# A change to a kernel

A Trainium2 kernel in Tile. Each change is traced through the code before it is run; then its result is given, and at the end why.

## The inputs

From the reference program:

~~~python
D_MODEL = 1024
BATCH = 1
SEQ = 256
DEPTH = 1
HEAD_DIM = 64
FOX_HEADS = 8
FOX_WIDTH = FOX_HEADS * HEAD_DIM
DIFF_HEADS = 4
DIFF_QK_WIDTH = DIFF_HEADS * 2 * HEAD_DIM
DIFF_V_DIM = 2 * HEAD_DIM
DIFF_V_WIDTH = DIFF_HEADS * DIFF_V_DIM
IN_WIDTH = 3 * FOX_WIDTH + FOX_HEADS + 2 * DIFF_QK_WIDTH + DIFF_V_WIDTH + 2 * D_MODEL
MEM_LEN = 256
CROSS_HEADS = 4
CROSS_WIDTH = CROSS_HEADS * HEAD_DIM
N_GROUPS = 4
EXPERTS_PER_GROUP = 8
N_EXPERTS = N_GROUPS * EXPERTS_PER_GROUP
TOP_K = 2
D_FF_EXPERT = 512
MOE_BLOCK = 256
Q_BLOCK = 128
ROPE_THETA = 10000.0
NORM_EPS = 1e-6
SUBLN_EPS = 1e-5
FGATE_BIAS_INIT = 3.0
DEPTH_2 = 2
CTX_LEN = 256
GRID_W = 64
N_MOD = 9
D_FF = 2816
EPS = 1e-6
A_HEADS = 4
A_HEAD_DIM = 128
A_WIDTH = A_HEADS * A_HEAD_DIM
MLSTM_CHUNK = 128
CONV_W = 3
B_GROUPS = 4
B_GROUP_DIM = 128
B_WIDTH = B_GROUPS * B_GROUP_DIM
SGU_CHUNK = 128
EVEN_IN = 4 * A_WIDTH + 4 * A_HEADS + 2 * B_WIDTH
EVEN_MIX = A_WIDTH + B_WIDTH
C_HEADS = 16
C_KV_HEADS = 4
def setup_inputs(seed=0):
    out = dict(first_inputs(seed))
    for name, value in second_inputs(seed + 1).items():
        if name != "x":
            out[name + "_2"] = value
    return out
def setup_inputs(seed=0):
    import zlib
    import numpy as np
    out = dict(_drawn_inputs(seed))
    spreads = {}
    factors = {'lambda_k1': 8.0,
     'lambda_q2': 8.0,
     'g_diff_sub': 3.488,
     'g_cross': 8.0,
     'g_mem': 8.0,
     'b_group': 32.344,
     'b_expert': 46.104,
     'g_final': 2.71,
     'mlstm_norm_2': 28.962,
     'sgu_norm_2': 23.516,
     'sgu_b_2': 11.827,
     'attn_sink_2': 200.0,
     'g_ffn': 8.0,
     'odd_w_out_2': 2.967}
    for name, (base, spread) in spreads.items():
        noise = np.random.default_rng([zlib.crc32(name.encode()), seed]).standard_normal(out[name].shape)
        drawn = base * np.exp(spread * noise) if base else spread * noise
        out[name] = __import__('jax').numpy.asarray(drawn.astype(out[name].dtype))
    for name, factor in factors.items():
        out[name] = (out[name] * factor).astype(out[name].dtype)
    return out
~~~

## The kernel

This version passes the check below. Parts that the changes do not touch are left out, as marked.

~~~python
import itertools
import math
from contextlib import ExitStack
import numpy as np
import concourse.bass as bass
import concourse.tile as tile
from concourse import mybir
from concourse._compat import with_exitstack
F32 = mybir.dt.float32
F32R = mybir.dt.float32r
BF16 = mybir.dt.bfloat16
I32 = mybir.dt.int32
AF = mybir.ActivationFunctionType
OP = mybir.AluOpType
AX = mybir.AxisListType
PSUM = bass.MemoryType.PSUM
D = 1024
KC = 8
T = 256
NEG = -1.0e30
BIG = 3.0e38
C_IDENT, C_UINC, C_ONES, C_LINC, C_USTR = 0, 128, 256, 384, 512
C_FOLD, C_IOTA, C_DIV4, C_MOD4 = 640, 672, 928, 960
C_PCOL, C_PM32, C_INVF, C_SGN, C_REV, C_SEL, C_N = 992, 993, 994, 995, 996, 1124, 1132
X_LOW, X_UP, X_ROPE, X_AX = 0, 1, 2, 3
ADA_TAGS = ("raw", "k4", "raw", "xh", "k4", "raw", "xl", "k4")
LOW = dict(f=(0, 1), b=(1, 1))
HALVES = (slice(0, 64), slice(64, 128))
ROUNDS = [list(range(4 * r, min(4 * r + 4, 22))) for r in range(6)]
class X2:
    def __init__(self, h, l):
        self.h, self.l = h, l
class Eng:
    def __init__(self, K, real, key):
        self.K, self.real, self.key = K, real, key
    def __getattr__(self, name):
        f = getattr(self.real, name)
        def call(*args, **kw):
            K = self.K
            if K.stream is not None:
                K.tc.cur_priority = K.stream.priority()
            r = f(*args, **kw)
            K.link(self.key, r)
            return r
        return call
class Engines:
    def __init__(self, K, nc):
        for key in ("tensor", "vector", "scalar", "gpsimd", "sync"):
            setattr(self, key, Eng(K, getattr(nc, key), key))
class Stream:
    def __init__(self, K, es, name, bufs, ps_bufs, unit):
        self.K, self.name, self.bufs = K, name, bufs
        self.pool = es.enter_context(K.tc.tile_pool(name=name, bufs=1))
        self.pp = es.enter_context(K.tc.tile_pool(name=name + "p", bufs=ps_bufs, space=PSUM))
        self.n = self.ada = self.lows = 0
        self.sq = None
        self.pool_low = LOW.get(name)
        self.unit = unit
        self.chain, self.side = {}, {}
        self.seg(0, 1)
    def seg(self, start, slope):
        self.start, self.slope, self.done = start, slope, 0.0
    def priority(self):
        return self.K.p0 + 10000000 + int(1000 * (self.start + self.slope * self.done))
    def low(self, nc):
        self.lows += 1
        return nc.gpsimd if self.pool_low and self.lows % self.pool_low[1] < self.pool_low[0] else nc.vector
    def t(self, tag, shape, dt=F32):
        self.n += 1
        return self.pool.tile(shape, dt, tag=tag, bufs=self.bufs[tag], name=f"{self.name}{tag}{self.n}")
    def ps(self, shape, dt=F32):
        self.n += 1
        return self.pp.tile(shape, dt, tag="ps", name=f"{self.name}ps{self.n}")
class Kern:
    def __init__(self, tc, I, dbg=None):
        self.tc, self.real, self.I, self.dbg = tc, tc.nc, I, dbg
        self.nc = Engines(self, tc.nc)
        self.cur = self.stream = None
        self.p0 = tc.cur_priority
        self.after = {}
    def link(self, key, r):
        if self.cur is None:
            return
        for prev in (self.cur.get(key), self.after.pop(key, None)):
            if prev is None:
                continue
            self.tc.add_manual_dep(
                r.ins, prev, mybir.DependencyInfo(mybir.DependencyClass.NoSync, mybir.DependencyReason.DATA),
                reason="stream order")
        self.cur[key] = r.ins.name
    def mm(self, out, lhsT, rhs, start, stop, **kw):
        self.nc.tensor.matmul(out, lhsT, rhs, start=start, stop=stop, **kw)
        if self.stream is not None:
            n = 1
            for d in rhs.shape[1:]:
                n *= d
            passes = 4 if rhs.dtype == F32 else 1
            self.stream.done += n * passes / 2400 * (min(out.shape[0], 128) / 128 if out.shape[0] == 32 else 1)
    def mm3(self, out, ah, al, bh, bl, start, stop):
        self.mm(out, ah, bh, start, False)
        self.mm(out, ah, bl, False, False)
        self.mm(out, al, bh, False, stop)
    def load(self, S, src):
        raw = S.t("raw", [128, S.unit])
        self.nc.sync.dma_start(raw, src)
        return raw
    def pair(self, S, src):
        if S.unit == 2048:
            raw = self.load(S, src)
            return raw[:, :1024], raw[:, 1024:]
        return [self.load(S, src[:, i * 1024:(i + 1) * 1024]) for i in range(2)]
    def misc(self, S, tag, shape, src, dt=F32):
        t = S.t(tag, shape, dt)
        self.real.gpsimd.dma_start(t, src)
        return t
    def split(self, S, src, n):
        keep, self.cur = self.cur, (S.side if self.cur is not None else None)
        h = S.t("sph", [128, n], F32R)
        l = S.t("spl", [128, n], F32R)
        self.nc.scalar.activation(h, src, AF.Copy)
        S.low(self.nc).tensor_tensor(l, src, h.bitcast(F32), op=OP.subtract)
        self.cur = keep
        return h, l
    def split_to(self, h, l, src, scale=None):
        nc = self.nc
        if scale is None:
            nc.scalar.activation(h, src, AF.Copy)
            nc.vector.tensor_tensor(l, src, h.bitcast(F32), op=OP.subtract)
        else:
            nc.scalar.activation(h, src, AF.Copy, scale=scale)
            nc.vector.scalar_tensor_tensor(l, src, scale, h.bitcast(F32), op0=OP.mult, op1=OP.subtract)
    def proj_f(self, S, raw, nk, X, out, k0=0, start=True, stop=True):
        for a in range(0, nk, 4):
            m = min(4, nk - a)
            h, l = self.split(S, raw[:, a * 128:(a + m) * 128], m * 128)
            for i in range(m):
                k = a + i
                self.mm3(out, h[:, i * 128:(i + 1) * 128], l[:, i * 128:(i + 1) * 128],
                         X.h[k0 + k], X.l[k0 + k], start and k == 0, stop and k == nk - 1)
    def proj_t(self, S, srcs, X, n, out2):
        k = 0
        for raw in (r for src in srcs for r in self.pair(S, src)):
            for a in range(0, 1024, 512):
                h, l = self.split(S, raw[:, a:a + 512], 512)
                for i in range(512 // n):
                    hs, ls = h[:, i * n:(i + 1) * n], l[:, i * n:(i + 1) * n]
                    for b in range(2):
                        s = slice(b * 128, (b + 1) * 128)
                        self.mm3(out2[b], X.h[k][:, s], X.l[k][:, s], hs, ls, k == 0, k == KC - 1)
                    k += 1
    def newton(self, S, src, n, scale, eps):
        nc = self.nc
        v, y, t = S.t("c", [128, n]), S.t("c", [128, n]), S.t("c", [128, n])
        nc.vector.tensor_scalar(v, src, scale, eps, op0=OP.mult, op1=OP.add)
        nc.vector.tensor_scalar(t.bitcast(I32), v.bitcast(I32), 1, None, op0=OP.arith_shift_right)
        nc.vector.tensor_scalar(y.bitcast(I32), t.bitcast(I32), -1.0, float(0x5F3759DF), op0=OP.mult, op1=OP.add)
        u = None
        if n == 2:
            u = S.t("c", [128, n])
            nc.vector.tensor_scalar(u, src, -0.5 * scale, -0.5 * eps, op0=OP.mult, op1=OP.add)
        for _ in range(3):
            if n == 2:
                for i in range(2):
                    nc.vector.scalar_tensor_tensor(t[:, i:i + 1], y[:, i:i + 1], u[:, i:i + 1], y[:, i:i + 1],
                                                   op0=OP.mult, op1=OP.mult)
            else:
                nc.vector.scalar_tensor_tensor(t, y, -0.5, y, op0=OP.mult, op1=OP.mult)
                nc.vector.tensor_tensor(t, t, v, op=OP.mult)
            nc.vector.scalar_tensor_tensor(y, t, 1.5, y, op0=OP.add, op1=OP.mult)
        return y
    def bcast(self, S, cols, n, out):
        d = S.t("k2" if n > 2 else "k1", [128, n, 128])
        self.nc.vector.tensor_tensor(d, self.ident[:, None, :].to_broadcast([128, n, 128]),
                                     cols[:, :, None].to_broadcast([128, n, 128]), op=OP.mult)
        self.mm(out, self.ones, d.rearrange("p a b -> p (a b)"), True, True)
    def sumsq_f(self, S, chunks, out):
        last = len(chunks) - 1
        for c, ap in enumerate(chunks):
            sq = S.t("k1", [128, T])
            self.nc.scalar.activation(sq, ap, AF.Square)
            for b in range(2):
                self.mm(out[:, b:b + 1], sq[:, b * 128:(b + 1) * 128], self.ones[:, 0:1],
                        c == 0 and b == 0, c == last, skip_group_check=True)
    def squares(self, S, res, d):
        nc = self.nc
        for e in [d - 2] * (d > 0) + [d] * (d == 6):
            sq = S.t("k2", [128, 2, T])
            if e == 6:
                for i in range(2):
                    nc.scalar.activation(sq[:, i], res[:, e + i], AF.Square)
                S.sq = [S.sq[:, 0], sq[:, 0], sq[:, 1]]
                continue
            nc.scalar.activation(sq, res[:, e:e + 2], AF.Square)
            if e == 0:
                S.sq = sq
            elif e == 2:
                nc.gpsimd.tensor_tensor(S.sq, S.sq, sq, op=OP.add)
            else:
                nc.vector.tensor_tensor(S.sq, S.sq, sq, op=OP.add)
                nc.vector.tensor_tensor(S.sq[:, 0], S.sq[:, 0], S.sq[:, 1], op=OP.add)
    def rstd_bcast(self, S, chunks, eps):
        st = S.ps([128, 512])
        if S.sq is not None:
            for i, sq in enumerate(S.sq):
                for b in range(2):
                    self.mm(st[:, b:b + 1], sq[:, b * 128:(b + 1) * 128], self.ones[:, 0:1], i == 0 and b == 0, i == 2,
                            skip_group_check=True)
            S.sq = None
        else:
            self.sumsq_f(S, chunks, st)
        r = self.newton(S, st[:, 0:2], 2, 1.0 / (128 * len(chunks)), eps)
        bc = S.ps([128, 512])
        self.bcast(S, r, 2, bc[:, :T])
        return bc[:, :T]
    def head_rstd(self, S, y, eps):
        st = S.ps([128, 512])
        for c in range(4):
            sq = S.t("k1", [128, T])
            self.nc.scalar.activation(sq, y[:, c], AF.Square)
            for b in range(2):
                self.mm(st[:, 2 * c + b:2 * c + b + 1], sq[:, b * 128:(b + 1) * 128], self.ones[:, 0:1], True, True)
        return self.newton(S, st[:, 0:8], 8, 1.0 / 128, eps)
    def head_bcast(self, S, rstd):
        for u in range(2):
            bc = S.ps([128, 512])
            self.bcast(S, rstd[:, 4 * u:4 * u + 4], 4, bc)
            for i in range(2):
                yield bc[:, i * T:(i + 1) * T]
    def split_all(self, S, chunks, scale=None):
        xh = S.t("xh", [128, KC, T], F32R)
        xl = S.t("xl", [128, KC, T], F32R)
        for c in range(KC):
            self.split_to(xh[:, c], xl[:, c], chunks[c], scale)
        return X2([xh[:, c] for c in range(KC)], [xl[:, c] for c in range(KC)])
    def out_proj(self, S, src, X, res, gate):
        nc = self.nc
        for u in range(4):
            raw = self.pair(S, src[u])
            p = S.ps([128, 2, T])
            for i in range(2):
                self.proj_f(S, raw[i], KC, X, p[:, i])
            if gate is None:
                nc.vector.tensor_tensor(res[:, 2 * u:2 * u + 2], res[:, 2 * u:2 * u + 2], p, op=OP.add)
            else:
                self.update(res, p, gate, 2 * u)
            self.squares(S, res, 2 * u)
    def update(self, res, p, gate, d):
        for i in range(2):
            self.nc.vector.scalar_tensor_tensor(res[:, d + i], p[:, i], gate[:, d + i:d + i + 1], res[:, d + i],
                                                op0=OP.mult, op1=OP.add)
    def norm(self, S, res, g, shift=None, eps=1e-6, tag=None):
        nc = self.nc
        bc = self.rstd_bcast(S, res, eps)
        if tag is None:
            xh, xl = S.t("xh", [128, KC, T], F32R), S.t("xl", [128, KC, T], F32R)
            X = X2([xh[:, c] for c in range(KC)], [xl[:, c] for c in range(KC)])
        else:
            hh, ll = ([S.t(tag, [128, 4, T], F32R) for _ in range(2)] for _ in range(2))
            X = X2([hh[c // 4][:, c % 4] for c in range(KC)], [ll[c // 4][:, c % 4] for c in range(KC)])
# ... lines 260 to 273 left out
    def gated(self, S, src, n, out=None):
        nc = self.nc
        tag = "k1" if n <= 256 else "k2"
        t = S.t(tag, [128, n])
        nc.scalar.activation(t, src, AF.Tanh, scale=0.5)
        a = out if out is not None else S.t(tag, [128, n])
        nc.vector.scalar_tensor_tensor(a, t, 1.0, src, op0=OP.add, op1=OP.mult)
        return a
    def ffn(self, S, res, X, l, j, gate, other=()):
        nc = self.nc
        w_in, w_out = self.I["ffn_in"], self.I["ffn_out"]
        hh, hl = {}, {}
        tiles = {}
        def gate_up(f):
            raw = self.pair(S, w_in[l, j, f])
            if f == 0:
                p = [S.ps([128, 512])[:, :T] for _ in range(2)]
                for k0 in range(0, KC, 4):
                    w = [self.split(S, raw[s][:, k0 * 128:(k0 + 4) * 128], 512) for s in range(2)]
                    for k in range(4):
                        for s in range(2):
                            q = slice(k * 128, (k + 1) * 128)
                            self.mm3(p[s], w[s][0][:, q], w[s][1][:, q], X.h[k0 + k], X.l[k0 + k],
                                     k0 + k == 0, k0 + k == KC - 1)
            else:
                p = S.ps([128, 2, T])
                p = [p[:, 0], p[:, 1]]
                for s in range(2):
                    self.proj_f(S, raw[s], KC, X, p[s])
            a = self.gated(S, p[0], T)
            h = S.t("k1", [128, T])
            nc.vector.scalar_tensor_tensor(h, a, 0.5, p[1], op0=OP.mult, op1=OP.mult)
            if f % 2 == 0:
                tiles[f // 2] = S.t("k4", [128, 2, 2, T], F32R)
            th = tiles[f // 2]
            hh[f], hl[f] = th[:, f % 2, 0], th[:, f % 2, 1]
            self.split_to(hh[f], hl[f], h)
        def down(r):
            fs = ROUNDS[r]
            n = len(fs)
            p = None
            for u in range(n // 2):
                raw = self.pair(S, w_out[l, j, 2 * r + u])
                for a in range(4):
                    wh, wl = self.split(S, raw[a // 2][:, (a % 2) * 512:(a % 2) * 512 + 512], 512)
                    for dd in range(4 // n):
                        d = (u * 4 + a) * 4 // n + dd
                        if d % 2 == 0:
                            p = S.ps([128, 2, T])
                        for i, f in enumerate(fs):
                            q = slice((dd * n + i) * 128, (dd * n + i + 1) * 128)
                            self.mm3(p[:, d % 2], wh[:, q], wl[:, q], hh[f], hl[f], i == 0, i == n - 1)
                        if d % 2 == 1:
                            self.update(res, p, gate, d - 1)
                            if r == len(ROUNDS) - 1:
                                self.squares(S, res, d - 1)
        done = 0
        for r, fs in enumerate(ROUNDS):
            ahead = fs[-1] + 2 if r < len(ROUNDS) - 2 else 22
            while done < ahead:
                gate_up(done)
                done += 1
                for _ in itertools.islice(other, 2):
                    pass
            down(r)
    def mods_col(self, l, m, r):
        return self.mods[:, l, m, r, :]
    def ada(self, S, l, ms, tags):
        nc = self.nc
        for m in ms:
            p = S.ps([128, 512])
            for k in range(KC):
                tag = tags[S.ada % len(tags)]
                S.ada += 1
                raw = S.t(tag, [128, 1024])
# ... lines 349 to 359 left out
            if m in (1, 4, 7):
                nc.vector.tensor_scalar(out, out, 1.0, None, op0=OP.add)
            elif m in (2, 8):
                nc.vector.tensor_scalar(out, out, 0.5, None, op0=OP.mult)
            yield
    def logsig(self, S, z, shape):
        nc = self.nc
        def tile():
            t = S.t("c", [128, 16])
            if len(shape) == 2:
                return t.rearrange("p (a b) -> p a b", b=shape[1])
            return t.rearrange("p (a b c) -> p a b c", b=shape[1], c=shape[2])
        e, r, t2, q = (tile() for _ in range(4))
        nc.scalar.activation(e, z, AF.Abs)
        nc.scalar.activation(e, e, AF.Exp, scale=-1.0)
# ... lines 375 to 381 left out
        nc.vector.scalar_tensor_tensor(q, q, 1.0, e, op0=OP.add, op1=OP.mult)
        nc.vector.tensor_scalar(r, z, 0.0, None, op0=OP.min)
        nc.vector.scalar_tensor_tensor(r, q, -2.0, r, op0=OP.mult, op1=OP.add)
        return r
    def gates(self, S, src, n, X, bias, out):
        w = self.misc(S, "wg", [128, KC * n], src)
        h, l = S.t("wg", [128, KC * n], F32R), S.t("wg", [128, KC * n], F32R)
        self.split_to(h, l, w)
        p = S.ps([128, 512])
        for b in range(2):
            t = slice(b * 128, (b + 1) * 128)
            for k in range(KC):
                q = slice(k * n, (k + 1) * n)
                self.mm3(p[:, b * n:(b + 1) * n], X.h[k][:, t], X.l[k][:, t], h[:, q], l[:, q], k == 0, k == KC - 1)
        self.nc.vector.tensor_tensor(out, p[:, 0:2 * n].rearrange("p (b n) -> p b n", b=2),
                                     bias[:, None, :].to_broadcast([128, 2, n]), op=OP.add)
    def doubled(self, S):
        t = S.t("c72", [128, 2, 72])
        self.nc.vector.memset(t, 0.0)
        return t, t[:, :, 0:8], t[:, :, 64:72]
    def rows_hl(self, p, R):
        self.nc.scalar.activation(R, p, AF.Copy)
        self.nc.vector.tensor_tensor(R[64:72], p[64:72], R[64:72].bitcast(F32), op=OP.subtract)
    def softmax(self, S, ps, nks):
        nc = self.nc
        n = len(ps)
        nm, sm = S.t("c", [128, n, 2]), S.t("c", [128, n, 2])
        P = [S.t("k2", [128, 2, T]) for _ in range(n)]
        for i, p in enumerate(ps):
            if nks[0] == nks[1]:
                nc.vector.tensor_reduce(nm[:, i], p, axis=AX.X, op=OP.max, negate=True)
            else:
                for b, nk in enumerate(nks):
                    nc.vector.tensor_reduce(nm[:, i, b:b + 1], p[:, b, :nk], axis=AX.X, op=OP.max, negate=True)
            for b, nk in enumerate(nks):
                nc.scalar.activation(P[i][:, b, :nk], p[:, b, :nk], AF.Exp, bias=nm[:, i, b:b + 1],
# ... lines 418 to 420 left out
    def scaled(self, P, r, nks):
        for b, nk in enumerate(nks):
            self.nc.vector.tensor_scalar(P[:, b, :nk], P[:, b, :nk], r[:, b:b + 1], None, op0=OP.mult)
    def rope_tables(self, S):
# ... lines 425 to 434 left out
        lim = 3.1415925
        nc.vector.tensor_scalar(a, a, lim, -lim, op0=OP.min, op1=OP.max)
        rt = S.t("rope", [128, 2, T])
        h = S.t("k1", [128, T])
        nc.scalar.activation(h, a, AF.Sin, scale=0.5)
# ... lines 440 to 444 left out
    def rope(self, S, p, out, cos, sin, perm, scale):
        nc = self.nc
        q = S.t("k1", [128, T])
        nc.scalar.activation(q, p, AF.Copy, scale=scale)
        p2 = S.ps([128, 512])
        self.mm(p2[:, :T], perm, q, True, True)
        t = S.t("k1", [128, T])
        nc.vector.tensor_tensor(t, p2[:, :T], sin, op=OP.mult)
        nc.vector.tensor_tensor(out, q, cos, op=OP.mult)
        nc.vector.tensor_tensor(out, out, t, op=OP.add)
    def first_block(self, S):
        nc, I = self.nc, self.I
        xres = self.xres
        ident = self.ident
        X = self.norm(S, [xres[:, c] for c in range(KC)], self.gains[:, 0])
        mx = self.norm(S, [self.mem[c // 4][:, c % 4] for c in range(KC)], self.gains[:, 2], tag="k4")
        rt = self.rope_tables(S)
        z = S.t("c", [128, 2, 8])
        self.gates(S, I["w_fl"], 8, X, self.small["b_fgate"], z)
        ls = self.logsig(S, z, (2, 8))
        def values(src):
            p2 = [S.ps([128, 512]) for _ in range(2)]
            self.proj_t(S, [src[u] for u in range(2)], X, 512, p2)
            v = S.t("k4", [128, 2, 512])
            for b in range(2):
                nc.scalar.activation(v[:, b], p2[b], AF.Copy)
            return v
# ... lines 472 to 482 left out
        CK = (128, 256)
        def causal(p, b):
            self.mm(p[:, b, b * 128:(b + 1) * 128], self.ident_b, self.low_b, False, b == 1, skip_group_check=True)
        perm = self.misc(S, "ld", [128, 128], I["mats"][:, X_ROPE])
        def queries(src, c, rope):
            raw = self.pair(S, src[c])
            p = S.ps([128, 2, T])
            out = []
# ... lines 491 to 501 left out
        kc, vc = self.kcx, self.vcx
        raw = self.pair(S, I["w_ck"])
        p = S.ps([128, 2, T])
        for n in range(2):
# ... lines 506 to 509 left out
        for b in range(2):
            nc.vector.tensor_copy(vc[:, b], p2[b][:, :T])
        yah, yal = S.t("k4", [128, 4, T], F32R), S.t("k4", [128, 4, T], F32R)
        for c in range(4):
            q, k = qk
# ... lines 515 to 531 left out
            PT = S.t("k4", [128, 2, 2, T])
# ... lines 533 to 544 left out
        vd = values(I["w_dv"])
        yd = S.t("k4", [128, 4, T])
        for c in range(4):
            q, k = qk
# ... lines 549 to 561 left out
            for b, nk in enumerate(CK):
                A = S.t("k1", [128, T])
# ... lines 564 to 568 left out
            AT = S.t("k2", [128, 2, T])
# ... lines 570 to 583 left out
        def branch_gates(n):
            p = S.ps([128, 2, T])
            ts = []
            raw = self.pair(S, I["w_g"][n])
            for s in range(2):
                self.proj_f(S, raw[s], KC, X, p[:, s])
            for s in range(2):
                t = S.t("k1", [128, T])
                nc.scalar.activation(t, p[:, s], AF.Tanh, scale=0.5)
                ts.append(t)
            return ts
        rstd = self.head_rstd(S, yd, 1e-5)
        ahead = branch_gates(0)
        ybh, ybl = S.t("k4", [128, 4, T], F32R), S.t("k4", [128, 4, T], F32R)
        for c, bc in enumerate(self.head_bcast(S, rstd)):
            nc.vector.scalar_tensor_tensor(yd[:, c], yd[:, c], self.gdiff, bc, op0=OP.mult, op1=OP.mult)
# ... lines 600 to 602 left out
        XA = X2([yah[:, i] for i in range(4)], [yal[:, i] for i in range(4)])
        XB = X2([ybh[:, i] for i in range(4)], [ybl[:, i] for i in range(4)])
        mg = [S.t("k4", [128, 4, T]) for _ in range(2)]
        for n in range(8):
            ts = ahead if n == 0 else branch_gates(n)
            if n % 2 == 0:
                rb = self.load(S, I["w_br"][n // 2])
# ... lines 610 to 616 left out
        M = self.split_all(S, [mg[n // 4][:, n % 4] for n in range(8)], 0.5)
        self.out_proj(S, I["w_out"], M, xres, None)
        if self.dbg:
            self.dbg("x1", xres)
        X = self.norm(S, [xres[:, c] for c in range(KC)], self.gains[:, 1])
        raw = self.pair(S, I["w_cq"])
        q = S.t("k2", [128, 2, T])
        p = S.ps([128, 2, T])
        for n in range(2):
            self.proj_f(S, raw[n], KC, X, p[:, n])
        nc.scalar.activation(q, p, AF.Copy, scale=0.125)
        yy = S.t("k4", [128, 2, 2, T], F32R)
        ps = {}
        def scores(c):
            pp = [S.ps([128, 2, T]) for _ in range(2)]
            for b in range(2):
                for s, rows in enumerate(HALVES):
                    self.mm(pp[s][:, b], q[rows, c, b * 128:(b + 1) * 128], kc[rows, c], True, True)
            return pp
# ... lines 636 to 641 left out
        for c in range(2):
            PT = S.t("k4", [128, 2, 2, T])
# ... lines 644 to 658 left out
        Y = X2([yy[:, 0, 0], yy[:, 1, 0]], [yy[:, 0, 1], yy[:, 1, 1]])
        raw = self.load(S, I["w_co"])
# ... lines 661 to 668 left out
    def moe(self, S):
        nc, I, tc = self.nc, self.I, self.tc
        xres = self.xres
        n32 = [S.t("k4", [128, 4, T]) for _ in range(2)]
        keep = [n32[c // 4][:, c % 4] for c in range(KC)]
        bc = self.rstd_bcast(S, [xres[:, c] for c in range(KC)], 1e-6)
# ... lines 675 to 684 left out
        for b in range(2):
            for a in range(2):
# ... lines 687 to 690 left out
                self.split_to(hm[b][0][:, a * 512:(a + 1) * 512], hm[b][1][:, a * 512:(a + 1) * 512], pt)
        scratch = S.t("k4", [128, 1024])
        used = [0]
        def ct(n):
            used[0] += n
            return scratch[:, used[0] - n:used[0]]
# ... lines 697 to 699 left out
        L = ct(72).rearrange("p (b n) -> p b n", b=2)
        tt(L, p[:, :72].rearrange("p (b n) -> p b n", b=2),
           self.small["b_route"][:, None, :].to_broadcast([128, 2, 36]), op=OP.add)
        def first_max(src, n, fill):
            m, i1 = S.t("c", [128, 2]), S.t("c", [128, 2])
            eq, oh = ct(2 * n).rearrange("p (b n) -> p b n", b=2), ct(2 * n).rearrange("p (b n) -> p b n", b=2)
            io = iota[:, None, :n].to_broadcast([128, 2, n])
            red(m, src, axis=AX.X, op=OP.max)
            tt(eq, src, m[:, :, None].to_broadcast([128, 2, n]), op=OP.is_equal)
            ts(eq, eq, -fill, fill, op0=OP.mult, op1=OP.add)
            tt(eq, eq, io, op=OP.add)
            red(i1, eq, axis=AX.X, op=OP.min)
            tt(oh, io, i1[:, :, None].to_broadcast([128, 2, n]), op=OP.is_equal)
            return m, oh
        G = L[:, :, 0:4]
# ... lines 715 to 740 left out
        A = ct(64).rearrange("p (b n) -> p b n", b=2)
# ... lines 742 to 770 left out
        def onehot(base, n, b, shift=None):
            d = S.t("c", [128, 2])
            if shift is None:
                ts(d, dest[:, :, b], -float(base), None, op0=OP.add)
            else:
                tt(d, dest[:, :, b], shift.to_broadcast([128, 2]), op=OP.subtract)
            o, f = S.t("k1", [128, n], F32R), S.t("k1", [128, n])
            ts(f, iota[:, :n], d[:, 0:1], None, op0=OP.is_equal)
            stt(o, iota[:, :n], d[:, 1:2], f, op0=OP.is_equal, op1=OP.add)
            return o
        def scatter(slot):
            s = S.t("k1", [128, T])
            s2 = S.t("k1", [128, T])
            stt(s, rows[:, 0, 0], slot, rows[:, 1, 0], op0=OP.is_equal, op1=OP.mult)
            stt(s2, rows[:, 0, 1], slot, rows[:, 1, 1], op0=OP.is_equal, op1=OP.mult)
            tt(s, s, s2, op=OP.add)
            return s
        def combine(Y, s):
            for d in range(0, KC, 2):
                p = S.ps([128, 2, T])
                for i in range(2):
                    self.mm(p[:, i], Y[:, (d + i) * 128:(d + i + 1) * 128], s, True, True)
                nc.vector.tensor_tensor(xres[:, d:d + 2], xres[:, d:d + 2], p, op=OP.add)
        wg, wu, wd = I["w_eg"], I["w_eu"], I["w_ed"]
        def gather(pair):
            P = [onehot(256 * pair, 256, b) for b in range(2)]
            xg = [S.t("k4", [128, 4, T]) for _ in range(2)]
            for k in range(0, KC, 2):
                p = S.ps([128, 2, T])
                for i in range(2):
                    q = slice((k + i) * 128, (k + i + 1) * 128)
                    for b in range(2):
                        self.mm(p[:, i], hm[b][0][:, q], P[b], b == 0, False)
                        self.mm(p[:, i], hm[b][1][:, q], P[b], False, b == 1)
                nc.scalar.activation(xg[k // 4][:, k % 4:k % 4 + 2], p, AF.Copy)
            return xg
# ... lines 807 to 819 left out
        def experts_out(grp, a):
# ... lines 821 to 832 left out
            Y = S.t("k4", [128, 1024])
# ... lines 834 to 852 left out
        for a, src in enumerate((dest, w)):
# ... lines 854 to 864 left out
        def spill(e, j):
            def units(wt, u):
                return wt[bass.ds(e, 1), u:u + 4, :, bass.ds(j, 1)].rearrange("a k p b n -> p (a k) (b n)")
            P = [onehot(None, 32, b, base) for b in range(2)]
# ... lines 869 to 908 left out
            Y = S.t("k4", [128, 1024])
# ... lines 910 to 931 left out
    def conv_silu(self, S, p, n, scale, out):
        nc = self.nc
        w = self.conv
        x = S.t("k1", [128, T])
        nc.scalar.activation(x, p, AF.Copy, scale=w[:, 1, n:n + 1])
        nc.vector.scalar_tensor_tensor(x[:, 1:], p[:, :T - 1], w[:, 0, n:n + 1], x[:, 1:], op0=OP.mult, op1=OP.add)
        nc.vector.scalar_tensor_tensor(x[:, :T - 1], p[:, 1:], w[:, 2, n:n + 1], x[:, :T - 1],
                                       op0=OP.mult, op1=OP.add)
        t = S.t("k1", [128, T])
        nc.scalar.activation(t, x, AF.Tanh, scale=0.5)
        nc.vector.tensor_scalar(x, x, 0.5 * scale, None, op0=OP.mult)
        nc.vector.scalar_tensor_tensor(out, t, 1.0, x, op0=OP.add, op1=OP.mult)
    def gelu(self, S, src, n, out):
        nc = self.nc
        tag = "k1" if n <= 256 else "k2"
        s, x = S.t(tag, [128, n]), S.t(tag, [128, n])
        nc.scalar.activation(s, src, AF.Square)
        nc.scalar.activation(x, src, AF.Copy, scale=0.5)
        nc.vector.tensor_scalar(s, s, 0.044715, 1.0, op0=OP.mult, op1=OP.add)
        nc.vector.tensor_tensor(s, s, src, op=OP.mult)
        nc.scalar.activation(s, s, AF.Tanh, scale=math.sqrt(2.0 / math.pi))
        nc.vector.scalar_tensor_tensor(out, s, 1.0, x, op0=OP.add, op1=OP.mult)
    def even(self, S, res, X, gate, r):
        nc, I = self.nc, self.I
# ... lines 956 to 979 left out
        B = S.t("gc", [128, 2, 2, 4])
# ... lines 981 to 992 left out
        R = self.ctx_r if r == 1 else S.t("rope", [128, T], F32R)[:72]
# ... lines 994 to 1005 left out
        M = [mix[i // 4][:, i % 4] for i in range(8)]
        def project(h):
            raw = self.pair(S, I["e_qk"][h])
            p = S.ps([128, 2, T])
            for s in range(2):
                self.proj_f(S, raw[s], KC, X, p[:, s])
            q, k = S.t("q1", [128, T]), S.t("q1", [128, T])
            self.conv_silu(S, p[:, 0], h, 1.0, q)
            self.conv_silu(S, p[:, 1], 4 + h, 128.0 ** -0.5, k)
            if r == 1:
                self.real.gpsimd.dma_start(self.d_k[:, h], k)
                return q, None, k
            return q, self.misc(S, "ld", [128, T], self.d_k[:, h]), k
# ... lines 1019 to 1062 left out
        def weights(h, q, kc, k):
# ... lines 1064 to 1088 left out
            nc.vector.scalar_tensor_tensor(rs, den, -1.0, den, op0=OP.mult, op1=OP.max)
            tt(rs, rs, eb[:, :, :, h], op=OP.max)
            nc.vector.reciprocal(rs, rs)
            n = (own + 1) * 128
# ... lines 1093 to 1100 left out
        def attend(h, ws):
            ph = S.ps([128, 512])
            for b in range(2):
# ... lines 1104 to 1106 left out
                AT = S.t("k2", [128, nb * 128])
# ... lines 1108 to 1116 left out
        def out_gates(u):
            raw = self.pair(S, I["e_o"][u])
            p = S.ps([128, 2, T])
            for i in range(2):
                self.proj_f(S, raw[i], KC, X, p[:, i])
            t = S.t("k2", [128, 2, T])
            nc.scalar.activation(t, p, AF.Tanh, scale=0.5)
            return t
# ... lines 1125 to 1137 left out
    def odd_kv(self, S, X, k, v, rope):
        nc, I = self.nc, self.I
        raw = self.pair(S, I["o_k"])
        p = S.ps([128, 2, T])
        for n in range(2):
# ... lines 1143 to 1152 left out
    def odd(self, S, S2, res, X, gate):
        nc, I = self.nc, self.I
# ... lines 1155 to 1163 left out
        def project(u):
            raw = self.pair(S, I["o_q"][u] if u >= 0 else I["o_k"])
            pq[u] = S.ps([128, 2, T])
            for i in range(2):
                self.proj_f(S, raw[i], KC, X, pq[u][:, i])
        def turn(u):
            p = pq.pop(u)
            for i in range(2):
                q = S.t("q1", [128, T]) if u >= 0 else k[:, i]
                self.rope(S, p[:, i], q, *rope, 0.125 if u >= 0 else 1.0)
                qs[2 * u + i] = q
        def values():
            p = [S.ps([128, 512]) for _ in range(2)]
            self.proj_t(S, [I["o_v"]], X, T, [q[:, :T] for q in p])
            for b in range(2):
                nc.scalar.activation(v[:, b], p[b][:, :T], AF.Copy)
        def scores(n):
            j, b = n // 2, n % 2
            c = j // 4
            P = S2.t("k4", [128, 2, 512])
# ... lines 1184 to 1190 left out
            for s, pq in enumerate(pqs):
                self.mm(pq[:, o:o + 128], self.ident_b, self.up_b if b else self.low_b, False, True)
                nc.vector.tensor_reduce(nm[:, s:s + 1], pq, axis=AX.X, op=OP.max, negate=True)
            nc.vector.scalar_tensor_tensor(nm, sink, -1.0, nm, op0=OP.mult, op1=OP.min)
            nc.vector.tensor_tensor(sk, sink, nm, op=OP.add)
            for s in range(2):
# ... lines 1197 to 1199 left out
        def shares(P, sm, sk):
            nc.vector.tensor_tensor(sm, sm, sk, op=OP.add)
            nc.vector.reciprocal(sm, sm)
            nc.scalar.activation(P[:, 0], P[:, 0], AF.Copy, scale=sm[:, 0:1])
            nc.vector.tensor_scalar(P[:, 1], P[:, 1], sm[:, 1:2], None, op0=OP.mult)
        def flip(P, PT, b):
            pts = [S2.ps([128, 4, 128]) for _ in range(2)]
            for s in range(2):
                for i in range(4):
                    nc.tensor.transpose(pts[s][:, i], P[:, s, i * 128:(i + 1) * 128], self.ident)
            nc.vector.tensor_copy(PT[0][:, :, b * 128:(b + 1) * 128], pts[0])
            nc.scalar.activation(PT[1][:, :, b * 128:(b + 1) * 128], pts[1], AF.Copy)
# ... lines 1212 to 1216 left out
        P = {0: scores(0), 1: scores(1)}
# ... lines 1218 to 1220 left out
        for n in range(16):
            j, b = n // 2, n % 2
            if b == 0:
                PT = [S.t("k4", [128, 4, T]) for _ in range(2)]
# ... lines 1225 to 1242 left out
        Y = self.split_all(S, [y[:, j] for j in range(KC)])
        self.out_proj(S, I["o_out"], Y, res, gate)
    def modulated(self, S, res, l, m, r):
        return self.norm(S, [res[:, c] for c in range(KC)], self.mods_col(l, m + 1, r), shift=self.mods_col(l, m, r))
    def setup(self, S, es):
        nc, tc, I = self.nc, self.tc, self.I
        cp = es.enter_context(tc.tile_pool(name="cst", bufs=1))
        sp = self.real.sync
        def const(name, shape, src, dt=F32):
            t = cp.tile(shape, dt, name=name)
            self.real.gpsimd.dma_start(t, src)
            return t
        def first(name, shape, src):
            t = cp.tile(shape, F32, name=name)
            sp.dma_start(t, src)
            return t
# ... lines 1259 to 1263 left out
        self.ones = self.cst[:, C_ONES:C_ONES + 128]
        self.mem = [S.t("k4", [128, 4, T]) for _ in range(2)]
        for i in range(2):
            sp.dma_start(self.mem[i], I["mem"][i])
        mb = cp.tile([128, 3, 128], BF16, name="maskb")
# ... lines 1269 to 1272 left out
        sl = cp.tile([128, 8], F32R, name="sel")
# ... lines 1274 to 1276 left out
        def small(name, n, parts=128):
            t = cp.tile([128, n], F32, name="s_" + name)
            src = I[name]
            self.real.gpsimd.dma_start(t[:parts], src if parts == src.shape[0] else src.to_broadcast([parts, n]))
            self.small[name] = t[:parts]
# ... lines 1282 to 1285 left out
        pr, sm = S.t("q1", [128, 2, 64]), cp.tile([128, 4], F32, name="lams")
# ... lines 1287 to 1296 left out
        self.kcx = cp.tile([128, 2, T], F32, name="kcx")
        self.vcx = cp.tile([128, 2, T], F32, name="vcx")
        self.ctx_lf = cp.tile([128, 2, 2, 4], F32, name="ctxlf")
        self.ctx_r = cp.tile([128, T], F32R, name="ctxr")[:72]
        self.ctx_m = cp.tile([128, 1], F32, name="ctxm")[:64]
        self.mods = cp.tile([128, 2, 9, 2, 8], F32, name="mods")
        ct = cp.tile([128, 8, 2], F32, name="ctan")
        nc.scalar.activation(ct, cc, AF.Tanh, scale=0.5)
        nc.vector.scalar_tensor_tensor(ct, ct, 1.0, cc, op0=OP.add, op1=OP.mult)
        self.sc = cp.tile([128, 8, 32], F32, name="scol")
# ... lines 1307 to 1316 left out
        self.d_k = self.dram.tile([128, 4, T], F32, name="dk")
        self.d_v = self.dram.tile([128, 2, 512], F32, name="dv")
        self.d_kc = self.dram.tile([128, 2, T], F32, name="dkc")
        self.d_vc = self.dram.tile([128, 2, T], F32, name="dvc")
SEG = dict(first=(-5000, 1), ada=(0, 0), c0a=(300, 1.25), c0b=(530, 1.3), c0c=(680, 1.3), ada1=(950, 3), c1a=(1050, 3.4),
           route=(-5000, 1), moe=(375, 2.6), tok=(1050, 1.38))
@with_exitstack
def kernel_body(ctx: ExitStack, tc: tile.TileContext, I, out, dbg=None, stop=None):
    K = Kern(tc, I, dbg)
    nc = K.nc
    fore = Stream(K, ctx, "f", dict(raw=3, sph=3, spl=3, xh=1, xl=1, k1=7, k2=4, k4=6, c=16, q1=4, dg=2,
                                    ld=1, dst=6, wg=3, gc=5, c72=1, rope=1), 5, 2048)
    back = Stream(K, ctx, "b", dict(raw=3, sph=3, spl=3, xh=1, xl=1, k1=5, k2=4, k4=3, c=16, q1=2, wg=3, gc=4, c72=1),
                  3, 1024)
    K.dram = ctx.enter_context(tc.tile_pool(name="dram", bufs=1, space=bass.MemoryType.DRAM))
    K.setup(fore, ctx)
    def context():
# ... lines 1334 to 1339 left out
        X = K.modulated(back, c, 0, 0, 1)
# ... lines 1341 to 1344 left out
        X = K.modulated(back, c, 0, 3, 1)
# ... lines 1346 to 1349 left out
        X = K.modulated(back, c, 0, 6, 1)
# ... lines 1351 to 1353 left out
    def context_last():
# ... lines 1355 to 1357 left out
        X = K.modulated(back, c, 1, 0, 1)
# ... lines 1359 to 1361 left out
        X = K.modulated(back, c, 1, 3, 1)
# ... lines 1363 to 1366 left out
    def tokens(l):
        x = K.xres
        X = K.modulated(fore, x, l, 0, 0)
# ... lines 1370 to 1372 left out
        X = K.modulated(fore, x, l, 3, 0)
# ... lines 1374 to 1379 left out
        X = K.modulated(fore, x, l, 6, 0)
# ... lines 1381 to 1406 left out
def _units(w):
    k, n = w.shape
    return w.reshape(k // 128, 128, n // 128, 128).transpose(2, 1, 0, 3).reshape(n // 128, 128, k)
def _rows(w, n):
    per = 2048 // n
    return w.reshape(-1, per, 128, n).transpose(0, 2, 1, 3).reshape(-1, 128, 2048)
def _pairs(a, b=None):
    if b is None:
        a, b = a[0::2], a[1::2]
    return np.concatenate([a, b], -1)
def _cols(v):
    v = v.reshape(v.shape[:-1] + (-1, 128))
    return np.moveaxis(v, -1, 0)
def _feature(x):
    return x.T.reshape(8, 128, 256).transpose(1, 0, 2)
def _consts():
    c = np.zeros((128, C_N), np.float32)
# ... lines 1424 to 1441 left out
def _mats():
    i, j = np.arange(128)[:, None], np.arange(128)[None, :]
    return np.stack([np.where(j <= i, 0.0, NEG), np.where(j >= i, 0.0, NEG), (i ^ 32) == j, (i ^ 1) == j],
                    1).astype(np.float32)
def _axial():
    inv = np.float32(10000.0) ** (-np.arange(16, dtype=np.float32) / np.float32(16))
    t = np.arange(256)
    ang = np.concatenate([(t // 64).astype(np.float32)[:, None] * inv, (t % 64).astype(np.float32)[:, None] * inv], 1)
    f = (np.arange(128) % 64) // 2
    a = np.zeros((128, 2, 256), np.float32)
    a[:, 0] = np.cos(ang.astype(np.float64))[:, f].T
    a[:, 1] = np.sin(ang.astype(np.float64))[:, f].T * np.where(np.arange(128) % 2 == 0, -1.0, 1.0)[:, None]
    return a
def _arrays(i):
    w_in, L = i["w_in"][0], {}
# ... lines 1457 to 1460 left out
    L["ctx"] = _feature(i["ctx_2"][0])
    L["positions"] = i["positions"].reshape(1, 256)
    L["gains"] = _cols(np.stack([i["g_mix"][0], i["g_cross"][0], i["g_mem"][0], i["g_ffn"][0], i["g_final"],
                                 i["final_norm_2"]]))
    L["b_fgate"] = i["b_fgate"].reshape(1, 8)
    L["b_route"] = np.concatenate([i["b_group"], i["b_expert"]], 1)
    L["lam"] = np.concatenate([i["lambda_q1"], i["lambda_k1"], i["lambda_q2"], i["lambda_k2"]], 1)
    L["g_diff"] = i["g_diff_sub"].reshape(128, 1)
    L["w_f"] = _pairs(_units(w_in[:, 0:512]), _units(w_in[:, 512:1024]))
    L["w_fv"] = _rows(w_in[:, 1024:1536], 512)
    L["w_fl"] = w_in[:, 1536:1544].reshape(8, 128, 8).transpose(1, 0, 2).reshape(128, 64)
    L["w_d"] = _pairs(_units(w_in[:, 1544:2056]), _units(w_in[:, 2056:2568]))
    L["w_dv"] = _rows(w_in[:, 2568:3080], 512)
    L["w_g"] = _pairs(_units(w_in[:, 3080:4104]), _units(w_in[:, 4104:5128]))
    L["w_br"] = _pairs(_pairs(_units(i["w_branch_a"][0]), _units(i["w_branch_b"][0])))
    L["w_out"] = _pairs(_units(i["w_out"][0]))
    L["w_cq"] = _pairs(_units(i["w_cq"][0]))[0]
    L["w_ck"], L["w_cv"] = _pairs(_units(i["w_ckv"][0][:, :256]))[0], _rows(i["w_ckv"][0][:, 256:], 256)[0]
    L["w_co"] = _units(i["w_co"][0]).transpose(1, 0, 2).reshape(128, 2048)
    L["w_route"] = np.concatenate([i["w_group"][0], i["w_expert"][0]], 1).reshape(8, 128, 36).transpose(1, 0, 2)
    for n, k in (("w_eg", "w_exp_gate"), ("w_eu", "w_exp_up")):
        L[n] = i[k][0].reshape(8, 4, 8, 128, 512).transpose(0, 2, 3, 1, 4)
    L["w_ed"] = i["w_exp_down"][0].reshape(8, 4, 4, 128, 2, 512).transpose(0, 2, 4, 3, 1, 5).reshape(8, 8, 128, 4, 512)
    L["c2"] = np.stack([i["c_2"][0], i["c_ctx_2"]], 1).reshape(8, 128, 2).transpose(1, 0, 2)
    L["ada_w"] = i["ada_w_2"].reshape(2, 4, 2, 128, 9, 1024).transpose(0, 4, 1, 3, 2, 5).reshape(2, 9, 4, 128, 2048)
    L["ada_b"] = _cols(i["ada_b_2"].reshape(2, 9, 1024))
    L["ffn_in"] = np.stack([np.stack([_pairs(_units(w[:, :2816]), _units(w[:, 2816:])) for w in a])
                            for a in i["ffn_w_in_2"]])
    fo = i["ffn_w_out_2"].reshape(2, 2, 22, 128, 8, 128)
    a = fo[:, :, :20].reshape(2, 2, 5, 4, 128, 2, 4, 128).transpose(0, 1, 2, 5, 4, 6, 3, 7).reshape(2, 2, 10, 128, 2048)
    b = fo[:, :, 20:].transpose(0, 1, 3, 4, 2, 5).reshape(2, 2, 1, 128, 2048)
    L["ffn_out"] = np.concatenate([a, b], 2)
    ew = i["even_w_in_2"][0]
    L["e_qk"] = _pairs(_units(ew[:, :512]), _units(ew[:, 512:1024]))
    L["e_v"] = _rows(ew[:, 1024:1536], 512)
    L["e_o"] = _pairs(_units(ew[:, 1536:2048]))
    L["e_g"] = ew[:, 2048:2064].reshape(8, 128, 16).transpose(1, 0, 2).reshape(128, 128)
    L["e_u"] = _pairs(_units(ew[:, 2064:2576]))
    L["e_sv"] = _rows(ew[:, 2576:3088], 512)
    eo = i["even_w_out_2"][0]
    L["e_out"] = _pairs(_units(np.concatenate([eo[512:], eo[:512]])))
    L["conv"] = _cols(i["mlstm_conv_2"][0])
    L["gate_b"] = i["mlstm_gate_b_2"][0].reshape(1, 16)
    L["mnorm"] = i["mlstm_norm_2"][0].T
    L["sgu_n"] = i["sgu_norm_2"][0].reshape(4, 128).T
    L["wsT"] = i["sgu_ws_2"][0].transpose(2, 0, 1)
    L["sgu_b"] = i["sgu_b_2"][0].reshape(1, 512)
    ow = i["odd_w_qkv_2"][0]
    order = np.array([4 * (2 * c + s) + k for c in range(2) for k in range(4) for s in range(2)])
    L["o_q"] = _pairs(_units(ow[:, :1024].reshape(1024, 16, 64)[:, order].reshape(1024, 1024)))
    L["o_k"] = _pairs(_units(ow[:, 1024:1280]))[0]
    L["o_v"] = _rows(ow[:, 1280:1536], 256)[0]
    L["o_out"] = _pairs(_units(i["odd_w_out_2"][0].reshape(16, 64, 1024)[order].reshape(1024, 1024)))
    L["sink"] = i["attn_sink_2"][:, order]
    return {k: np.ascontiguousarray(v) for k, v in L.items()}
def kernel(**inputs):
# ... lines 1517 to 1520 left out
    I = {k: nc.dram_tensor(f"in_{k}_dram", a.shape, mybir.dt.from_np(a.dtype), kind="ExternalInput").ap()
         for k, a in arrays.items()}
    out = nc.dram_tensor("out_0_dram", (128, KC, T), F32, kind="ExternalOutput").ap()
# ... lines 1524 to 1526 left out
    y = r.results[0]["out_0_dram"]
    return np.ascontiguousarray(y.transpose(1, 0, 2).reshape(1024, 256).T).reshape(1, 256, 1024)
~~~

## The check

Each version is built for the chip and then run in the instruction-level simulator with its race detector on. The run must end, and the outputs must be finite and agree with the reference within bounds. A version can fail by a data race, a semaphore race, a deadlock, NaN or inf, wrong values, a read of memory that it has not written, or a refusal by the build. The simulator fills memory that was never written with NaN and refuses most reads of bytes that still belong to an earlier tile. Tile gives a tile its slot at its first write; tiles of one tag take their slots in the order in which the code first writes them, while other ready work may be reordered; a deadlock over slots is found when the kernel is built.

## Change 1, to the kernel above

~~~diff
--- before.py
+++ after.py
@@ -26,7 +26,7 @@
 ADA_TAGS = ("raw", "k4", "raw", "xh", "k4", "raw", "xl", "k4")
 LOW = dict(f=(0, 1), b=(1, 1))
 HALVES = (slice(0, 64), slice(64, 128))
-ROUNDS = [list(range(4 * r, min(4 * r + 4, 22))) for r in range(6)]
+ROUNDS = [[0, 1]] + [list(range(f, f + 4)) for f in range(2, 22, 4)]
 class X2:
     def __init__(self, h, l):
         self.h, self.l = h, l
@@ -154,18 +154,9 @@
         nc.vector.tensor_scalar(v, src, scale, eps, op0=OP.mult, op1=OP.add)
         nc.vector.tensor_scalar(t.bitcast(I32), v.bitcast(I32), 1, None, op0=OP.arith_shift_right)
         nc.vector.tensor_scalar(y.bitcast(I32), t.bitcast(I32), -1.0, float(0x5F3759DF), op0=OP.mult, op1=OP.add)
-        u = None
-        if n == 2:
-            u = S.t("c", [128, n])
-            nc.vector.tensor_scalar(u, src, -0.5 * scale, -0.5 * eps, op0=OP.mult, op1=OP.add)
         for _ in range(3):
-            if n == 2:
-                for i in range(2):
-                    nc.vector.scalar_tensor_tensor(t[:, i:i + 1], y[:, i:i + 1], u[:, i:i + 1], y[:, i:i + 1],
-                                                   op0=OP.mult, op1=OP.mult)
-            else:
-                nc.vector.scalar_tensor_tensor(t, y, -0.5, y, op0=OP.mult, op1=OP.mult)
-                nc.vector.tensor_tensor(t, t, v, op=OP.mult)
+            nc.vector.scalar_tensor_tensor(t, y, -0.5, y, op0=OP.mult, op1=OP.mult)
+            nc.vector.tensor_tensor(t, t, v, op=OP.mult)
             nc.vector.scalar_tensor_tensor(y, t, 1.5, y, op0=OP.add, op1=OP.mult)
         return y
     def bcast(self, S, cols, n, out):
@@ -193,11 +184,10 @@
             nc.scalar.activation(sq, res[:, e:e + 2], AF.Square)
             if e == 0:
                 S.sq = sq
-            elif e == 2:
+            else:
                 nc.gpsimd.tensor_tensor(S.sq, S.sq, sq, op=OP.add)
-            else:
-                nc.vector.tensor_tensor(S.sq, S.sq, sq, op=OP.add)
-                nc.vector.tensor_tensor(S.sq[:, 0], S.sq[:, 0], S.sq[:, 1], op=OP.add)
+                if e == 4:
+                    nc.vector.tensor_tensor(S.sq[:, 0], S.sq[:, 0], S.sq[:, 1], op=OP.add)
     def rstd_bcast(self, S, chunks, eps):
         st = S.ps([128, 512])
         if S.sq is not None:
@@ -313,7 +303,7 @@
             n = len(fs)
             p = None
             for u in range(n // 2):
-                raw = self.pair(S, w_out[l, j, 2 * r + u])
+                raw = self.pair(S, w_out[l, j, max(2 * r - 1, 0) + u])
                 for a in range(4):
                     wh, wl = self.split(S, raw[a // 2][:, (a % 2) * 512:(a % 2) * 512 + 512], 512)
                     for dd in range(4 // n):
@@ -1487,9 +1477,9 @@
     L["ffn_in"] = np.stack([np.stack([_pairs(_units(w[:, :2816]), _units(w[:, 2816:])) for w in a])
                             for a in i["ffn_w_in_2"]])
     fo = i["ffn_w_out_2"].reshape(2, 2, 22, 128, 8, 128)
-    a = fo[:, :, :20].reshape(2, 2, 5, 4, 128, 2, 4, 128).transpose(0, 1, 2, 5, 4, 6, 3, 7).reshape(2, 2, 10, 128, 2048)
-    b = fo[:, :, 20:].transpose(0, 1, 3, 4, 2, 5).reshape(2, 2, 1, 128, 2048)
-    L["ffn_out"] = np.concatenate([a, b], 2)
+    a = fo[:, :, 2:].reshape(2, 2, 5, 4, 128, 2, 4, 128).transpose(0, 1, 2, 5, 4, 6, 3, 7).reshape(2, 2, 10, 128, 2048)
+    b = fo[:, :, :2].transpose(0, 1, 3, 4, 2, 5).reshape(2, 2, 1, 128, 2048)
+    L["ffn_out"] = np.concatenate([b, a], 2)
     ew = i["even_w_in_2"][0]
     L["e_qk"] = _pairs(_units(ew[:, :512]), _units(ew[:, 512:1024]))
     L["e_v"] = _rows(ew[:, 1024:1536], 512)
~~~

### Trace

1. The hunks in order.
 - `ROUNDS` becomes [0,1], [2..5], [6..9], [10..13], [14..17], [18..21]; the short round moves from last to first. It touches tags `k4`, `ps`, `raw`, `sph` and `spl`.
 - `newton`: the `u` tile (tag `c`) and the per-column branch for n == 2 go; every n takes the two-instruction form.
 - `squares`: the e == 4 accumulate moves from VectorE to GpSimd; the fold stays on VectorE.
 - `down`: the weight index becomes `max(2 * r - 1, 0) + u`.
 - `_arrays`: the two-chunk unit is put first in `ffn_out`.

2. Weight layout and index. Round 0: n = 2, u = 0, index max(-1, 0) + 0 = 0. Round 1: 1 and 2. Round 3: 5 and 6. Round 5: 9 and 10. The array has 1 + 10 = 11 units. Unit 0 is `fo[:, :, :2]` transposed to p, d, f, n, so column (d·2 + f)·128. In `down(0)`, d = a·4//2 + dd = 2a + dd, and `q` starts at (dd·2 + i)·128; inside the 512 columns of step a this is ((2a + dd)·2 + i)·128. It matches. For rounds 1 to 5, `fo[:, :, 2:]` has 20 chunks split 5 by 4, starting at chunk 2 as ROUNDS does; d = 4u + a, and `q` starts at i·128. It matches. The values of `down` are right.

3. `newton`. Old: t = y·u·y with u = -0.5·(scale·src + eps). New: t = -0.5·y·y, then t·v with v = scale·src + eps. The value is the same up to rounding. `v`, `y`, `t` are written before being read, all [128, 2] SBUF tiles, and one fewer `c` tile is taken per call. Closed by `nc.vector.tensor_scalar(v, src, scale, eps, ...)`.

4. `squares`. Is the operand legal on GpSimd? `S.sq` and `sq` are both `k2` tiles from `S.t`, in SBUF; the Trainium skill (PSUM page) bars GpSimd only from PSUM. At d = 2, e = 0 sets `S.sq`; d = 4 adds e = 2; d = 6 adds e = 4, folds, and then e = 6 builds the list. The VectorE fold reads what GpSimd wrote in the same tile, a tracked dependency that receives a semaphore. With the last round now n = 4, `squares(S, res, d - 1)` is called at d - 1 = 0, 2, 4, 6, as needed. Closed.

5. The lookahead in `ffn`. The line `ahead = fs[-1] + 2 if r < len(ROUNDS) - 2 else 22` is unchanged, and len is 6.
 - r = 0: ahead = 3; chunks 0, 1, 2; then `down(0)`.
 - r = 1: ahead = 7; chunks 3 to 6; `down(1)` reads 2 to 5.
 - r = 2: ahead = 11; chunks 7 to 10.
 - r = 3: ahead = 15; chunks 11 to 14; `down(3)` reads 10 to 13.
 - r = 4: ahead = 22; chunks 15 to 21; `down(4)` reads 14 to 17.
 - r = 5: none left; `down(5)` reads 18 to 21.
 Every chunk is produced before it is consumed in code order.

6. How many `k4` tiles are live? `tiles[f // 2] = S.t("k4", [128, 2, 2, T], F32R)` makes one per two chunks. At r = 1, tiles 1, 2, 3 are live: three. At r = 3, tiles 5, 6, 7: three. At r = 4, tile 7 (14, 15), tile 8 (16, 17), tile 9 (18, 19) and tile 10 (20, 21) are all written in code order before `down(4)` reads tiles 7 and 8: four. In the old rounds, r = 4 held chunks 16 to 21, tiles 8, 9, 10: three, and r = 0 held chunks 0 to 4, also three. Stream `f` has k4 = 6, stream `b` has k4 = 3. Question: can `b` get past the fourth tile by letting `down(4)` run early?

7. Does `ffn` run on `back`? The calls in `context` are left out, but the printed lines give `K.modulated(back, c, 0, 0, 1)`, `(back, c, 0, 3, 1)` and `(back, c, 0, 6, 1)`, the shift and scale of the three sublayers of nine modulations, with the gate slots 2 and 8 halved in `ada`. The first and third fit the two FFNs (index j of `ffn_in`). This is an inference but a close one.

8. Follow the fourth tile. `gate_up(20)` writes tile 10 in `split_to`: ScalarE writes `hh[20]`, then VectorE writes `hl[20]`. Its slot must come from tile 7, the oldest. Tile 7 is released only after every matmul of `down(4)` that reads `hh[14]`, `hh[15]` and their low halves, that is d = 0 to 7.

9. Can those matmuls complete while `split_to` for chunk 20 waits? `link` adds an edge from each instruction to the previous one of the same engine in the stream, so VectorE instructions of `b` keep code order; only `split` uses the separate `side` chain. TensorE is not blocked at once: the matmuls of `gate_up(21)` need weight splits on `side` and a PSUM slot, and chunk 20's PSUM tile is freed by the VectorE product `h` that precedes `split_to`. So chunk 21's matmuls can run and hold one `ps` slot, since its `gated` is chained behind chunk 20's `split_to`.

10. `b` has three `ps` slots, so two are left. `down(4)` with n = 4 takes a new `p` at d = 0, 2, 4 and 6. Those for d = 0 and d = 2 fit. The one for d = 4 needs a slot freed by `self.update(res, p, gate, d - 1)` at d = 1, or by chunk 21's `gated` and product. Both are behind the VectorE write of `hl[20]` in the chain (and chunk 21's tanh behind the ScalarE write of `hh[20]`). Hence the cycle: tile 10's write waits for tile 7's release; the release waits for the d = 4 to 7 matmuls; those wait for a PSUM slot; that slot waits for VectorE work chained after tile 10's write. No edge is optional once the chain is active.

11. Is the chain active? `link` returns if `self.cur is None`; where `cur` is set is in left-out lines. Each `Stream` carries `chain` and `side`, and `split` switches between them, so the chain is evidently set during stream work. Without it the matmuls of `down(4)` could be pulled ahead of the write and the cycle would be open.

12. Other rounds on `b`: r = 5 begins with tiles 9 and 10 and adds none. On `f`, four of six `k4` slots cause no pressure visible in the printed part. No further fault was found in the layout, the arithmetic or the operand legality.

13. Weighing: the numbers should come out right, but round 4 of each `back` FFN holds four `k4` tiles with three slots, and the PSUM pool of three with the VectorE order closes a loop. It does not depend on timing and is met when the slots are assigned, at the build. The forecast is a deadlock over slots; the remaining doubt is the left-out stream driver.

Verdict before the run: it deadlocks (chance of passing: 6 in 100).

### Result

The version deadlocked.

~~~text
DeadlockException: Deadlock detected!
Tile bk4596_3320 (needed by I-3321, InstActivation from kernel.py::42) is waiting for a slot of tag 'k4' of pool 'b' (bufs=3); all of that tag's slots are held by bk4485_2707, bk4538_3010, bk4567_3165.
Tile bps627_3482 (needed by I-3483, InstMatmult from kernel.py::42) is waiting for a slot of tag 'ps' of pool 'bp' (bufs=3); all of that tag's slots are held by bps599_3327, bps615_3408, bps620_3443.
Tile braw648_3624 (needed by I-3625, InstDMACopy from kernel.py::42) is waiting for a slot of tag 'raw' of pool 'b' (bufs=3); all of that tag's slots are held by braw624_3476, braw635_3548, braw636_3550.
Tile bsph633_3530 (needed by I-3532, InstActivation from kernel.py::42) is waiting for a slot of tag 'sph' of pool 'b' (bufs=3); all of that tag's slots are held by bsph625_3478, bsph628_3495, bsph630_3513.
Tile fraw1667_19278 (needed by I-19279, InstDMACopy from kernel.py::42) is waiting for a slot of tag 'raw' of pool 'f' (bufs=3); all of that tag's slots are held by fraw1627_19077, fraw1647_19172, fraw1648_19175.
Tile fsph1635_19128 (needed by I-19130, InstActivation from kernel.py::42) is waiting for a slot of tag 'sph' of pool 'f' (bufs=3); all of that tag's slots are held by fsph1629_19080, fsph1631_19096, fsph1633_19112.
If the tiles on a line above must be live at the same time, raise bufs= for their tag or give some of them another tag.
  line 1514, in kernel: with tile.TileContext(nc, schedule_with_timeline_sim=True) as tc:
~~~

## Trying a fix

Steps 6 to 10 found this fault. Tile bk4596 is tile 10, refused because bk4485, bk4538 and bk4567 are tiles 7, 8 and 9. Tile bps627 is d = 4 of `down(4)`; bps599 is chunk 21, bps615 and bps620 are d = 0 and 2. The `else 22` in `ahead` must become a bound.

~~~diff
--- before.py
+++ after.py
@@ -320,5 +320,5 @@
         done = 0
         for r, fs in enumerate(ROUNDS):
-            ahead = fs[-1] + 2 if r < len(ROUNDS) - 2 else 22
+            ahead = min(fs[-1] + 2, 22)
             while done < ahead:
                 gate_up(done)
~~~

Round 4 now stops after chunk 18, so tiles 7, 8 and 9 fill the three slots and `down(4)` can release tile 7. Round 5 makes chunks 19 to 21 and adds only tile 10. Rounds 0 to 3 keep their bounds, and all 22 chunks still precede their use. The remaining risk is a fault in the left-out callers, or one that the build stop hid, in the GpSimd accumulate or the shorter `newton`. Chance of passing: 90 in 100.

The patched version passed the check.

The run confirms that a bound of 19 in round 4 clears the slot deadlock and that the whole version meets the check; it was not run on a chip. The patch cures the fault. On `f`, whose six `k4` slots are more than the four tiles that `ffn` would hold there, it also gives up the code-order lookahead of chunks 19 to 21 before `down(4)`. The GpSimd accumulate, the shorter `newton` and the new weight layout passed only together.

## Why change 1 failed

A tile's slot comes free only after all accesses to that tile, and work chained behind a write that waits for the slot cannot help to free it. That a slot is given at the first write is in the check's text; release after all accessors is how Tile works. Before the change round 4 was [16..19], so with chunks up to 21 made, three tiles were live, 8 to 10, which is what `b` has. After it round 4 is [14..17], and the same bound of 22 makes four live, 7 to 10.

On a chip. The build stops while the instructions are being ordered, so no program exists and nothing reaches a chip.

The trace in hindsight. Steps 6 to 10 decided it.

Step 2 is false in "inside the 512 columns of step a this is ((2a + dd)·2 + i)·128": that is the column in the whole 2048-wide unit; inside the 512 it is (dd·2 + i)·128. The mapping still matches.

Step 3 is false in "one fewer `c` tile is taken per call": calls with n == 2 lose `u`, while `head_rstd`, with n = 8, never had it. For the same reason "all [128, 2] SBUF tiles" holds only for n == 2: the tiles are [128, n].

Step 7 inferred from partly printed calls that `ffn` runs on `back`, and step 11 that the chain is active; the left-out lines were not seen. The stuck `b` tiles support both. The pass of the patched version also shows that layout, `newton` and `squares` together meet the check.

To carry over. When work rounds are regrouped under a lookahead, recount for each stream the tiles live at the deepest lookahead against that stream's `bufs`, then follow whether the freeing work is chained behind the blocked write.
